# A change to a kernel

A Trainium2 kernel in raw Bass. Each change is traced through the code before it is run; then its result is given, and at the end why.

## The inputs

From the reference program:

~~~python
D_MODEL = 1024
BATCH = 1
SEQ = 128
DEPTH = 2
DEC_BATCH = 1
DEC_SEQ = 512
PAST_LEN = 128
GRID_W = 64
CHUNK = 128
N_MIXERS = 2
N_A = (DEPTH + 1) // 2
N_B = DEPTH // 2
A_HEADS = 4
A_DV = D_MODEL // A_HEADS
A_DK = A_DV // 2
A_IN = 2 * A_HEADS * A_DK + 2 * A_HEADS * A_DV + 4 * A_HEADS
A_FBIAS_LO = 3.0
A_FBIAS_HI = 6.0
B_HEADS = 8
B_DK = D_MODEL // B_HEADS
B_DV = 2 * D_MODEL // B_HEADS
B_IN = 2 * B_HEADS * B_DK + 2 * B_HEADS * B_DV
B_DECAY_BASE = 5.0
ROPE_BASE = 10000.0
D_FF = ((8 * D_MODEL // 3 + 127) // 128) * 128
CONV_W = 3
EPS = 1e-6
kernel_name = 'hybrid_mlstm_retention_diffusion_step'
F32 = jnp.float32
_drawn_inputs = setup_inputs
def setup_inputs(seed: int = 0) -> dict:
    key = jax.random.key(seed)
    ks = jax.random.split(key, 32)
    nrm = lambda k, shape, s: jax.random.normal(k, shape, F32) * s
    f_bias = jnp.linspace(A_FBIAS_LO, A_FBIAS_HI, A_HEADS, dtype=F32)
    b_gate = nrm(ks[10], (N_A, 4, A_HEADS), 0.1)
    b_gate = b_gate.at[:, 1].add(f_bias).at[:, 3].add(f_bias)
    decay = B_DECAY_BASE + jnp.arange(B_HEADS, dtype=F32) + nrm(ks[14], (N_B, 2, B_HEADS), 0.1)
    return {
        'x_prompt': nrm(ks[0], (BATCH, SEQ, D_MODEL), 1.0),
        'x_sample': nrm(ks[1], (DEC_BATCH, DEC_SEQ, D_MODEL), 1.0),
        'state_mlstm_C': nrm(ks[2], (DEC_BATCH, N_A, 2, A_HEADS, A_DK, A_DV), 0.5),
        'state_mlstm_n': nrm(ks[3], (DEC_BATCH, N_A, 2, A_HEADS, A_DK), 0.5),
        'state_mlstm_m': nrm(ks[4], (DEC_BATCH, N_A, 2, A_HEADS), 1.0),
        'state_ret_S': nrm(ks[5], (DEC_BATCH, N_B, 2, B_HEADS, B_DK, B_DV), 1.0),
        'c': nrm(ks[6], (DEC_BATCH, D_MODEL), 1.0),
        'c_ctx': nrm(ks[7], (D_MODEL,), 1.0),
        'norm_gain': 1.0 + nrm(ks[8], (DEPTH, 4, D_MODEL), 0.02),
        'ada_w': nrm(ks[9], (DEPTH, D_MODEL, 6 * D_MODEL), 0.5 * D_MODEL ** -0.5),
        'ada_b': nrm(ks[11], (DEPTH, 6 * D_MODEL), 0.1),
        'ml_w_in': nrm(ks[12], (N_A, D_MODEL, A_IN), D_MODEL ** -0.5),
        'ml_b_gate': b_gate,
        'ml_norm': 1.0 + nrm(ks[13], (N_A, A_HEADS, A_DV), 0.02),
        'ml_w_out': nrm(ks[15], (N_A, A_HEADS * A_DV, D_MODEL), (A_HEADS * A_DV) ** -0.5),
        'ret_w_in': nrm(ks[16], (N_B, D_MODEL, B_IN), D_MODEL ** -0.5),
        'ret_decay': decay,
        'ret_norm': 1.0 + nrm(ks[17], (N_B, B_HEADS, B_DV), 0.02),
        'ret_w_out': nrm(ks[18], (N_B, B_HEADS * B_DV, D_MODEL), (B_HEADS * B_DV) ** -0.5),
        'ffn_w_up': nrm(ks[19], (DEPTH, D_MODEL, 2 * D_FF), D_MODEL ** -0.5),
        'ffn_conv': nrm(ks[20], (DEPTH, CONV_W, 2 * D_FF), 0.5),
        'ffn_conv_b': nrm(ks[21], (DEPTH, 2 * D_FF), 0.02),
        'ffn_w_down': nrm(ks[22], (DEPTH, D_FF, D_MODEL), D_FF ** -0.5),
    }
def setup_inputs(seed=0):
    import zlib
    import numpy as np
    out = dict(_drawn_inputs(seed))
    spreads = {}
    factors = {'ml_norm': 7.803, 'ret_norm': 8.0, 'ffn_conv_b': 4.188}
    for name, (base, spread) in spreads.items():
        noise = np.random.default_rng([zlib.crc32(name.encode()), seed]).standard_normal(out[name].shape)
        drawn = base * np.exp(spread * noise) if base else spread * noise
        out[name] = __import__('jax').numpy.asarray(drawn.astype(out[name].dtype))
    for name, factor in factors.items():
        out[name] = (out[name] * factor).astype(out[name].dtype)
    return out
~~~

## The kernel

This version passes the check below. Parts that the changes do not touch are left out, as marked.

~~~python
from contextlib import ExitStack, contextmanager
import math
import numpy as np
import concourse.bass as bass
from concourse import mybir
F32 = mybir.dt.float32
F32R = mybir.dt.float32r
ACT = mybir.ActivationFunctionType
ALU = mybir.AluOpType
ds = bass.ds
P = 128
D_MODEL = 1024
# ... lines 13 to 15 left out
TOK = PROMPT + SAMPLE
# ... lines 17 to 59 left out
def hybrid_step(nc, x_prompt, x_sample, st_C, st_n, st_m, st_S, c_lat, c_ctx, norm_gain, ada_w, ada_b,
# ... lines 61 to 63 left out
    with ExitStack() as ctx:
        def sb(name, shape, stack=ctx, dt=F32):
            return stack.enter_context(nc.sbuf_tensor(name, shape, dt))
        def sem(name):
            return ctx.enter_context(nc.semaphore(name))
# ... lines 69 to 90 left out
        ident, mean_w, ones, add_rows = (common[:, 0:P], common[:, P:2 * P], common[:, 2 * P:3 * P],
# ... lines 92 to 157 left out
        for s in range(2):
            with ExitStack() as place:
                turn.append(sb(f"turn{s}", [P, UNIT], place))
            turn_low.append(sb(f"turn_low{s}", [P, UNIT], turn_mem, F32R))
# ... lines 162 to 180 left out
        PJ = ctx.enter_context(nc.psum_tensor("PJ", [P, 2, 2, 512], F32))
        AT = ctx.enter_context(nc.psum_tensor("AT", [P, 4, 512], F32))
        ATf = AT[:, :, :].rearrange("p b n -> p (b n)")
        def chunks(bank):
            return ATf[:, bank * 512:bank * 512 + TOK].rearrange("p (c l) -> p c l", l=P)
        mean_half = [AT[:, 2 + b, 0:HALF] for b in range(2)]
        rstd = ATf[:, 1024:1024 + TOK]
        lead_more = [AT[:, m::2, 0:HALF] for m in range(2)]
        ada_sums = AT[:, 1, :]
        ada_cols = AT[:, 0, :].rearrange("p (t j r) -> p j t r", t=4, j=4)
# ... lines 191 to 212 left out
        scaled_ready, u_ready, y_scaled, x_added = sem("scaled_ready"), sem("u_ready"), sem("y_scaled"), sem("x_added")
# ... lines 214 to 263 left out
        out_bank = [AT[:, 0, :], AT[:, 1, :], PJ[:, 0, 0, :], PJ[:, 0, 1, :], PJ[:, 1, 0, :], PJ[:, 1, 1, :], AT[:, 2, :],
                    AT[:, 3, :], AT[:, 0, :], AT[:, 1, :]]
        block = ctx.enter_context(nc.Block())
        @block.sync
        def _(sp):
            uses = [Tally() for _ in range(SLOTS)]
# ... lines 270 to 445 left out
        def _(pool):
# ... lines 447 to 562 left out
        def _(a):
# ... lines 564 to 566 left out
            outs = [Tally() for _ in range(SLOTS)]
            landed = [Tally() for _ in range(SLOTS)]
# ... lines 569 to 619 left out
            def y_half(gap, n, m, b, s):
                square_y(gap, n, PJ[:, s, b, 0:HALF])
                a.activation(uT[:, m, b * HALF:(b + 1) * HALF], PJ[:, s, b, 0:HALF], ACT.Copy).then_inc(pj_free[s], 1)
# ... lines 623 to 657 left out
            def start_row_out(c):
# ... lines 659 to 661 left out
                a.activation(ada_mem[:, c % 4, :], AT[:, c % 2, 0:2 * P], ACT.Copy).then_inc(
# ... lines 663 to 709 left out
            def gate_rows():
                a.wait_ge(ml_in, 16 * 10)
                banks = AT[:, 2:4, 0:HALF]
# ... lines 713 to 723 left out
            for layer in range(DEPTH):
# ... lines 725 to 735 left out
                def evac_qkv(first=False, after=None, led=False):
                    if first:
                        a.wait_ge(turned, turnn.add())
                    for t in range(4):
# ... lines 740 to 743 left out
                        else:
                            s = pj(t // 2)
                            a.activation(out, PJ[:, s, :, 0:HALF], ACT.Copy, scale=1.0 if t < 2 else DK ** -0.5
# ... lines 747 to 759 left out
                    for t in range(2 * CH):
                        s = pj(2 + t // CH)
                        a.activation(vt[:, t % CH, t // CH, 0:DV], PJ[:, s, 0, 0:DV], ACT.Copy).then_inc(pj_free[s], 1)
# ... lines 763 to 770 left out
                def evac_gate(t):
# ... lines 772 to 775 left out
                    a.activation(gt[:, t, :].rearrange("p (b t) -> p b t", b=2), PJ[:, s, :, 0:HALF],
# ... lines 777 to 781 left out
                if layer == 0:
                    for g in range(GROUPS[0]):
                        evac_qkv(g == 0)
                        if g == 0:
                            a.wait_ge(rowT_full, 1)
                            a.activation(eqcol[:, :, :].rearrange("p c r -> p (c r)"), AT[:, 3, 0:CH * 64], ACT.Exp
# ... lines 788 to 871 left out
                if layer == 0:
# ... lines 873 to 876 left out
                    for m in range(OUT0_FULL):
                        s = pj(0)
                        for b in range(2):
                            square_y(0, 2 * m + b, PJ[:, s, b, 0:HALF])
                        a.activation(uT[:, m, :].rearrange("p (b t) -> p b t", b=2), PJ[:, s, :, 0:HALF], ACT.Copy
# ... lines 882 to 920 left out
                def up_pair(t, tile, s_in, led=False):
                    for b in range(2):
# ... lines 923 to 928 left out
                        a.activation(conv[:, b, :].rearrange("p (b t) -> p b t", b=2),
                                     lead_more[b] if led else PJ[:, s, :, 0:HALF],
# ... lines 931 to 987 left out
        def _(v):
# ... lines 989 to 991 left out
            outs = [Tally() for _ in range(SLOTS)]
# ... lines 993 to 1005 left out
            def first_rstd():
                v.wait_ge(std_ready, stn.add())
                link(v.reciprocal(tok_rstd[:, :], tok_rstd[:, :]))
                v.tensor_tensor(diag[:, :, :], ident.unsqueeze(1).to_broadcast([P, CH, P]),
                                tok_rstd[:, :].unsqueeze(2).to_broadcast([P, CH, P]), ALU.mult).then_inc(diag_ready, 1)
                v.wait_ge(rstd_full, 1)
# ... lines 1012 to 1086 left out
            def start_modulate(c):
# ... lines 1088 to 1091 left out
                out = AT[:, c % 2, 2 * P + 4 * c:2 * P + 4 * c + 4]
# ... lines 1093 to 1119 left out
            v.memset(AT[:, 0:2, 0:2 * P], 0.0).then_inc(sums_zero, 1)
            s = pj_turned()
            v.tensor_copy(cols[:, :], PJ[:, s, :, :].rearrange("p b n -> p (b n)")[:, 0:COLS]).then_inc(pj_free[s], 1)
            for c in range(CH):
                s = pj_turned()
                v.tensor_copy(xT[:, :, c * P:(c + 1) * P], PJ[:, s, :, :].rearrange("p b (k t) -> p (b k) t", t=P)
                              ).then_inc(pj_free[s], 1)
            for layer in range(DEPTH):
                if layer == 0:
                    first_rstd()
# ... lines 1130 to 1182 left out
                    v.tensor_copy(bcol[:, :, :].rearrange("p c r -> p (c r)"), AT[:, 2, 0:CH * 64]).then_inc(bcol_ready, 1)
# ... lines 1184 to 1205 left out
                def ret_diagonal():
                    v.wait_ge(ret_exp, 3)
                    link(v.tensor_tensor(Dm[:, :, :], Dm[:, :, :], ident.unsqueeze(1).to_broadcast([P, B_HEADS, P]), ALU.add))
# ... lines 1209 to 1235 left out
                if layer == 0:
                    for h in range(A_HEADS):
# ... lines 1238 to 1280 left out
                        for d in range(2):
                            v.wait_ge(ds_full, 2 * h + d + 1)
                            ins = v.tensor_copy(Cout[:, d, :], AT[:, 0, 0:DV + 1])
                            if d == 1:
                                ins.then_inc(out_staged, 1)
                            for n in range(1, 4):
                                c = n if d == 0 else CH - n
                                ins = (v.scalar_tensor_tensor(Cst[:, d, n, :], Cst[:, d, n - 1, :],
                                                            wsdec[:, d, 1, c:c + 1], AT[:, n, 0:DV + 1],
# ... lines 1290 to 1295 left out
                        for c in range(CH):
                            b = 2 * (c % 2)
                            v.wait_ge(o_full, CH * h + c + 1)
                            den = AT[:, b:b + 2, DV]
# ... lines 1300 to 1302 left out
                            link(v.tensor_scalar(hn[:, c, :], AT[:, b, 0:DV], dn[:, 0:1], None, ALU.mult))
                            v.scalar_tensor_tensor(hn[:, c, :], AT[:, b + 1, 0:DV], dn[:, 1:2], hn[:, c, :],
# ... lines 1305 to 1310 left out
                else:
                    scnt, dcnt, ocnt, gcount, swn = (Tally() for _ in range(5))
# ... lines 1313 to 1427 left out
                def taps(t, b, led=False):
                    if led:
                        src, done = lead_more[b], lead_taps
                    else:
                        s = pjn.n % 2
                        pjn.add()
                        src, done = PJ[:, s, :, 0:HALF], pj_free[s]
# ... lines 1435 to 1458 left out
                def down_tile(m, slot):
                    s = pj(slot)
                    v.tensor_copy(uT[:, ds(m, 1), :].rearrange("p a (b t) -> p (a b) t", b=2), PJ[:, s, :, 0:HALF]
# ... lines 1462 to 1465 left out
                for kind, turns, first in FFN:
# ... lines 1467 to 1477 left out
                    else:
# ... lines 1479 to 1484 left out
                        else:
                            gap = 2 * layer + 1
                            for t in range(DOWN_HALF):
# ... lines 1488 to 1490 left out
                                v.tensor_tensor(y, PJ[:, s, b, 0:HALF], y, ALU.add).then_inc(pj_free[s], 1)
# ... lines 1492 to 1505 left out
        def _(pe):
            full = [Tally() for _ in range(SLOTS)]
            pjn, free = Tally(), [Tally(), Tally()]
            hrn, splits = Tally(), [Tally(), Tally()]
            scn, stc, qzn, hnn, ron = (Tally() for _ in range(5))
# ... lines 1511 to 1515 left out
            def pj_slot():
                s = pjn.n % 2
                pjn.add()
                pe.wait_ge(pj_free[s], free[s].now())
                free[s].add()
                return s
            def first_rstd():
                pe.wait_ge(diag_ready, 1)
                d = diag[:, :, :].rearrange("p c t -> p (c t)")
                pe.matmul(rstd[:, 0:512], ones, d[:, 0:512], start=True, stop=True)
                pe.matmul(rstd[:, 512:TOK], ones, d[:, 512:TOK], start=True, stop=True).then_inc(rstd_full, 1)
# ... lines 1527 to 1546 left out
            s = pj_slot()
            for n in range(5):
                ins = pe.transpose(PJ[:, s, n // 4, (n % 4) * P:(n % 4 + 1) * P], rows[:, n, :], ident)
# ... lines 1550 to 1552 left out
            def start_step(c):
# ... lines 1554 to 1556 left out
                for odd in range(2):
                    for j in range(4):
                        k = 2 * j + odd
                        w = 32 if k == 0 else 2
                        ins = pe.matmul(AT[32 * j:32 * j + w, c % 2, 0:2 * P], silu(k), rows_at[:, k, :, :],
                                        start=(odd == 0), stop=(odd == 1))
                ins.then_inc(start_made, 1)
            def start_turn(c):
                if c < KT - 1:
                    pe.wait_ge(start_row, c + 1)
                else:
                    pe.wait_ge(ada_row, 1)
                for b in range(2):
                    at = 2 * P + 4 * c + 2 * b
                    ins = pe.matmul(AT[:, c % 2, at:at + 2], ada_mem[:, c % 4, b * P:(b + 1) * P], add_rows, start=True, stop=True)
                ins.then_inc(start_turned if c < KT - 1 else ada_done, 1)
            def ada_out(j, k):
                return ada_sums[32 * j:32 * j + (32 if k == 0 else 2), :]
            def ada_step(part, k, slot, rows_at):
                unit(slot)
                for j in range(4):
                    ins = pe.matmul(ada_out(j, k), silu(k), rows_at[:, j * 512:(j + 1) * 512],
                                    start=(k == 0), stop=(k == KT - 1))
                ins.then_inc(made[slot], 1)
            def early_step(n, part, k):
                if k == 0:
                    pe.wait_ge(ada_row, part)
                pe.wait_ge(early_full[n % 2], 16 * (n // 2 + 1))
                rows_at = early[:, n % 2, :] if n < 2 * KT else h_units[:, n % 2, :] if n < TURN_N else turn[n % 2]
                for j in range(4):
                    ins = pe.matmul(ada_out(j, k), silu(k), rows_at[:, j * 512:(j + 1) * 512],
                                    start=(k == 0), stop=(k == KT - 1))
                ins.then_inc(early_made[n % 2], 1)
            def ada_turn(part):
                pe.wait_ge(ada_row, part + 1)
                pe.wait_ge(mod_ready, part)
                for t in range(4):
                    ins = pe.transpose(AT[:, 0, t * P:(t + 1) * P], ada_rows[:, t * P:(t + 1) * P], ident)
                ins.then_inc(ada_done, 1)
            def project_split(weights_high, weights_low, kts, at, step, high, low, s, source_ready=None):
                for k in range(kts):
                    if source_ready:
                        split, before = source_ready
                        pe.wait_ge(split, before + k + 1)
                    for n, (w, x) in enumerate(((weights_high, high), (weights_high, low), (weights_low, high))):
                        for b in range(2):
                            ins = pe.matmul(PJ[:, s, b, 0:HALF], w[:, at + k * step:at + k * step + P],
                                            x[:, k, b * HALF:(b + 1) * HALF],
                                            start=(k == 0 and n == 0), stop=(k == kts - 1 and n == 2))
                return ins
            def half_tile(weights_high, weights_low, kts, at, step, high, low, s, b, before=None, ks=None):
                for k in ks or range(kts):
                    if before:
                        before(k)
                    for n, (w, x) in enumerate(((weights_high, high), (weights_high, low), (weights_low, high))):
                        ins = pe.matmul(PJ[:, s, b, 0:HALF], w[:, at + k * step:at + k * step + P],
                                        x[:, k, b * HALF:(b + 1) * HALF],
                                        start=(k == 0 and n == 0), stop=(k == kts - 1 and n == 2))
                return ins
            def lead_tile(b, m, ks, out, high, low, ats, step):
                for k in ks:
                    at = ats[m] + k * step
                    for n, (w, x) in enumerate(((high, u_high), (high, u_low), (low, u_high))):
                        ins = pe.matmul(out, w[:, at:at + P], x[:, k, b * HALF:(b + 1) * HALF],
                                        start=(k == 0 and n == 0), stop=(k == KT - 1 and n == 2))
                return ins
            def lead_pair(gap, weights_high, weights_low, ats, step, slot, beside, between=None, more=None):
                slots = [pj_slot(), pj_slot()]
                for k in range(KT):
                    pe.wait_ge(ul_ready, u_count(gap, 0, k))
                    for m in range(2):
                        lead_tile(0, m, (k,), PJ[:, slots[m], 0, 0:HALF], weights_high, weights_low, ats, step)
                    if k == 0:
                        y_stat_last(gap)
                for k in range(KT):
                    x_stat_second(gap, k)
                    if beside:
                        beside(k)
                if between:
                    between()
                if more:
                    pe.wait_ge(l_split[1], splits[1].add())
                    for m in range(2):
                        lead_tile(0, m, range(KT), lead_more[m][:, 0, :], w_high[1], more, ats, step)
                for k in range(KT):
                    pe.wait_ge(ul_ready, u_count(gap, 1, k))
                    for m in range(2):
                        ins = lead_tile(1, m, (k,), PJ[:, slots[m], 1, 0:HALF], weights_high, weights_low, ats, step)
                        if k == KT - 1:
                            ins.then_inc(made[slot], 1)
# ... lines 1647 to 1652 stand in the diff
                for k in range(KT):
# ... lines 1654 to 1666 stand in the diff
                    for n, (w, x) in enumerate(((w_high[0], u_high), (w_high[0], u_low), (ring_low[0], u_high))):
                        for b in range(2):
                            ins = pe.matmul(PJ[:, s, b, 0:HALF], w[:, at:at + P], x[:, c, b * HALF:(b + 1) * HALF],
# ... lines 1670 to 1682 stand in the diff
                def gate_products():
                    pe.wait_ge(ml_in, 16 * 10)
                    for k in range(KT):
                        pe.wait_ge(u_ready, k + 1)
                        for b in range(2):
                            ins = pe.matmul(AT[:, 2 + b, 0:HALF], wg[:, k, :, :].rearrange("p b r -> p (b r)"),
                                            uT[:, k, b * HALF:(b + 1) * HALF], start=(k == 0), stop=(k == KT - 1))
                    ins.then_inc(turned, 1)
                def turn_gate_rows():
                    pe.wait_ge(rowb_ready, 1)
                    for n, row in enumerate((ri, rf)):
                        for c in range(CH):
                            ins = pe.transpose(AT[:, 2 + n, c * 64:(c + 1) * 64], row[:, c * P:(c + 1) * P], ident[0:64, 0:64])
                    ins.then_inc(rowT_full, 1)
                    pe.wait_ge(bcol_ready, 2)
                def split_unit(slot):
                    full[slot].add()
                    pe.wait_ge(l_split[slot % 2], splits[slot % 2].add())
                def project_unit(slot, m, source_ready=None):
                    s = pj_slot()
                    project_split(w_high[slot % 2], ring_low[slot], KT, m * P, 256, u_high, u_low, s,
                                  source_ready).then_inc(made[slot], 1)
                def project_piece(s, m, ks):
                    for k in ks:
                        for n, (w, x) in enumerate(((w_high[0], u_high), (w_high[0], u_low), (ring_low[0], u_high))):
                            for b in range(2):
                                ins = pe.matmul(PJ[:, s, b, 0:HALF], w[:, k * 256 + m * P:k * 256 + (m + 1) * P],
                                                x[:, k, b * HALF:(b + 1) * HALF],
                                                start=(k == 0 and n == 0), stop=(k == KT - 1 and n == 2))
                    if ks[-1] == KT - 1:
                        ins.then_inc(made[0], 1)
                def gate(t):
                    if t % 2 == 0:
                        split_unit(t // 2)
                    project_unit(t // 2, t % 2)
                def q_tile(m, source_ready=None):
                    if m == 0:
                        split_unit(0)
                    project_unit(0, m, source_ready)
                def kv(after=None, led=False):
                    if not led:
                        split_unit(1)
                        for m in range(2):
                            project_unit(1, m)
                            if after:
                                after(2 + m)
                    for hh in range(2):
                        split_unit(2 + hh)
                        for c in range(CH):
                            s = pj_slot()
                            for k in range(KT):
                                for n, (x, w) in enumerate(((u_high, w_high[hh]), (u_high, ring_low[2 + hh]),
                                                            (u_low, w_high[hh]))):
                                    ins = pe.matmul(PJ[:, s, 0, 0:DV], x[:, k, c * P:(c + 1) * P],
                                                    w[:, k * DV:(k + 1) * DV], start=(k == 0 and n == 0),
                                                    stop=(k == KT - 1 and n == 2))
                            ins.then_inc(made[2 + hh], 1)
                            if after:
                                after(4 + hh * CH + c)
                def scores(hh):
                    for c in range(CH):
                        pe.matmul(chunks(0)[:, c, :], qk[:, 2 + hh, c * P:(c + 1) * P], qk[:, hh, c * P:(c + 1) * P],
                                  start=True, stop=True)
                    for c in range(CH):
                        ins = pe.transpose(chunks(2)[:, c, :], qk[:, 2 + hh, c * P:(c + 1) * P], ident)
                    ins.then_inc(score_full, 1)
                def turn_back():
                    pe.wait_ge(hn_ready, hnn.add())
                    for vh in range(2):
                        for c in range(CH):
                            ins = pe.transpose(chunks(2 * vh)[:, c, :], hn[:, c, vh * P:(vh + 1) * P], ident)
                    ins.then_inc(ht_full, 1)
                out_slots = {}
                def out_ahead(*products):
                    for m, ks in products:
                        if m not in out_slots:
                            if m == 0:
                                unit(0)
                            out_slots[m] = pj_slot()
                        s = out_slots[m]
                        for k in ks:
                            for b in range(2):
                                ins = pe.matmul(PJ[:, s, b, 0:HALF], ring[0][:, (2 * k + m) * P:(2 * k + m + 1) * P],
# ... lines 1766 to 1768 left out
                def out_ahead_split(*products):
                    for m, ks in products:
                        if m not in out_slots:
                            split_unit(2 + m)
                            out_slots[m] = pj_slot()
                        for k in ks:
                            pe.wait_ge(htl_ready, KT + k + 1)
                            for n, (w, x) in enumerate(((w_high[m], h_both), (w_high[m], hT_low), (ring_low[2 + m], h_both))):
                                ins = pe.matmul(PJ[:, out_slots[m], 0, 0:HALF], w[:, k * P:(k + 1) * P], x[:, k, 0:HALF],
# ... lines 1778 to 1784 left out
                if layer == 0:
# ... lines 1786 to 1788 left out
                    for g in range(GROUPS[0]):
# ... lines 1790 to 1797 left out
                        for hh in range(2):
# ... lines 1799 to 1812 left out
                            if in_pieces:
                                if hh == 1:
                                    split_unit(0)
                                piece_slot = pj_slot()
# ... lines 1817 to 1822 left out
                            for d in range(2):
# ... lines 1824 to 1828 left out
                                for n in range(4):
                                    c = n if d == 0 or n == 0 else CH - n
                                    ins = pe.matmul(AT[:, n, 0:DV + 1], kz[d][:, c, :], vt[:, c, hh, :], start=True, stop=True)
# ... lines 1832 to 1838 left out
                            for c in range(CH):
                                if c >= 2:
                                    pe.wait_ge(o_free, CH * h + c - 1)
                                for d in range(2):
                                    o = AT[:, 2 * (c % 2) + d, 0:DV + 1]
# ... lines 1844 to 1909 left out
                if layer == 0:
# ... lines 1911 to 1921 left out
                    for t in range(2 * OUT0_HALF):
# ... lines 1923 to 1937 left out
                        half_tile(OUT0_HIGH[j], ring_low[j], KT, (m % 2) * P, 2 * P, h_both[:, 0:KT, :], h_both[:, KT:, :],
                                  pj_slot(), b, before).then_inc(made[j], 1)
# ... lines 1940 to 1950 left out
                else:
                    out_ahead_split((0, range(10, 2 * KT)), (1, range(10, 2 * KT)))
                    early_step(TURN_N, P_TURN, 0)
                    for u in range(2, 2 * KT):
# ... lines 1955 to 1972 left out
                        half_tile(w_high[j], low, 2 * KT, 0, P, h_both, hT_low, pj_slot(), b, before
# ... lines 1974 to 1978 left out
                for kind, turns, first in FFN:
                    out_per = 2 if kind == "up" else 1
                    def ffn_unit(j, source_ready=None):
                        pe.wait_ge(l_split[j], splits[j].add())
                        for b in range(out_per):
                            s = pj_slot()
# ... lines 1985 to 1989 left out
                    if kind == "down" and first > 0:
                        gap = 2 * layer + 1
                        first_slots = []
                        for ks in (range(HALVES[1] - 1), range(HALVES[1] - 1, HALVES[1])):
                            for t in range(2):
                                if ks[0] == 0:
                                    pe.wait_ge(l_split[t], splits[t].add())
                                    first_slots.append(pj_slot())
# ... lines 1998 to 2001 left out
                        for t in range(2, DOWN_HALF):
# ... lines 2003 to 2013 left out
                            half_tile(w_high[j], w_low[j], HALVES[1], 0, P, act_high, act_low, pj_slot(), b, before
# ... lines 2015 to 2031 left out
            def out_turn(n, k):
                c = OUT_ORDER[n][0]
                ins = pe.transpose(out_bank[n][:, (k % 4) * P:(k % 4 + 1) * P], xT[:, k, c * P:(c + 1) * P], ident)
# ... lines 2035 to 2057 left out
def shape_constants():
    one = np.arange(P)
    common = np.concatenate([np.eye(P), np.full((P, P), 1.0 / D_MODEL), np.ones((P, P)),
# ... lines 2061 to 2086 left out
def kernel(**inputs):
# ... lines 2088 to 2092 left out
    for name, a in {**given, **{"k_" + n: a for n, a in shape_constants().items()}}.items():
        arrays[f"in_{name}"] = a
        args.append(nc.dram_tensor(f"in_{name}", a.shape, mybir.dt.from_np(a.dtype), kind="ExternalInput").ap())
    for i, shape in enumerate(_OUTS):
        args.append(nc.dram_tensor(f"out_{i}", shape, F32, kind="ExternalOutput").ap())
    args.append(nc.dram_tensor("x_saved_dram", (P, KT, TOK), F32, kind="Internal").ap())
# ... lines 2099 to 2101 left out
~~~

## The check

Each version is built for the chip and then run in the instruction-level simulator with its race detector on. The run must end, and the outputs must be finite and agree with the reference within bounds. A version can fail by a data race, a semaphore race, a deadlock, NaN or inf, wrong values, a read of memory that it has not written, or a refusal by the build. The simulator fills memory that was never written with NaN and refuses most reads of bytes that still belong to an earlier tile.

## Change 1, to the kernel above

~~~diff
--- before.py
+++ after.py
@@ -1647,6 +1647,9 @@
                 if more:
                     for m in range(2):
                         lead_tile(1, m, range(KT), lead_more[m][:, 1, :], w_high[1], more, ats, step).then_inc(made[1], 1)
+            def keep_busy(n):
+                for _ in range(n):
+                    pe.matmul(PJ[:, start_slots[0], 0, 0:P], ident, ones, start=True, stop=True)
             for c in range(CH):
                 pe.wait_ge(x_in[c], 16)
                 s = pj_slot()
@@ -1654,13 +1657,13 @@
                     ins = pe.transpose(PJ[:, s, k // 4, (k % 4) * P:(k % 4 + 1) * P], xin[:, c, k * P:(k + 1) * P], ident)
                 ins.then_inc(turned, 1)
             pe.wait_ge(silu_ready, 2)
-            start_slots = []
+            start_slots = [pj_slot()]
             pe.wait_ge(sums_zero, 1)
             def start_tiles(c):
                 if c == 0:
                     full[0].add()
                     pe.wait_ge(l_split[0], splits[0].add())
-                    start_slots.extend((pj_slot(), pj_slot()))
+                    start_slots.append(pj_slot())
                 pe.wait_ge(ul_ready, c + 1)
                 for m, s in enumerate(start_slots):
                     at = c * 256 + m * P
@@ -1670,13 +1673,15 @@
                                             start=(c == 0 and n == 0), stop=(c == KT - 1 and n == 2))
                     if c == KT - 1:
                         ins.then_inc(made[0], 1)
+            keep_busy(10)
+            first_rstd()
             for c in range(KT):
                 start_step(c)
-                if c == 0:
-                    first_rstd()
                 if c >= 2:
                     start_tiles(c - 2)
                 start_turn(c)
+                if c < 2:
+                    keep_busy((13, 6)[c])
             start_tiles(KT - 2)
             start_tiles(KT - 1)
             for layer in range(DEPTH):
~~~

### Trace

1. The hunks, in order.
- Hunk 1 adds `keep_busy(n)`: n matmuls of `ident` by `ones` into `PJ[:, start_slots[0], 0, 0:P]`, with no semaphore.
- Hunk 2 takes the first of the two start slots early, before the `sums_zero` wait. `start_tiles(0)` then appends only the second.
- Hunk 3 adds `keep_busy(10)`, moves `first_rstd()` from after `start_step(0)` to before it, and adds 13 and 6 dummy matmuls after `start_turn(0)` and `start_turn(1)`.

2. Slot numbers. PE takes one slot for `rows` (pjn 0, slot 0). TOK is 128+512=640, so CH is 5, and the chunk transposes take pjn 1..5, which are slots 1,0,1,0,1. The new `start_slots = [pj_slot()]` takes pjn 6, slot 0. The append in `start_tiles(0)` takes pjn 7, slot 1. Does anything take a slot between them? `first_rstd`, `start_turn` and `keep_busy` call no `pj_slot`, and `start_step`'s printed matmuls go to AT; three of its lines are left out. The sequence starting at pjn 6 was 0,1 before and is 0,1 now, so `enumerate(start_slots)` still gives m=0 slot 0 and m=1 slot 1. The consumers' alternation stays in step.

3. Slot 0's free count. Earlier users of slot 0 are `rows`, chunk 1 and chunk 3, three in all. Each is released by a DVE copy ending in `.then_inc(pj_free[s], 1)`: one for `cols`, and one each for the `xT` chunks. The count required is the one the old call required, because no other use of slot 0 came between. Can this earlier wait block? DVE runs `v.memset(...).then_inc(sums_zero, 1)`, then `cols`, then the five chunk copies, all of which depend only on PE transposes already issued. Nothing there waits for a start product, so the wait is met.

4. Race on PJ slot 0, bank 0. The last reader before the filler is DVE's copy of chunk 3, and its completion increments `pj_free[0]`, which PE waited on. DVE may still be copying chunk 4 from slot 1. PJ is `[P, 2, 2, 512]` in fp32, so each (s, b) is 2 KiB, one bank, and slot 1 occupies other banks than (0,0). No two engines are in bank (0,0) together.

5. Do the fillers destroy an accumulation? `start_tiles(c - 2)` first runs at c=2. Trip c=0: `start_step(0)`, `start_turn(0)`, 13 fillers. Trip c=1: `start_step(1)`, `start_turn(1)`, 6 fillers. Trip c=2: `start_step(2)`, `start_tiles(0)`, `start_turn(2)`, no filler because of `if c < 2`. Trip c=7 and the two tail calls also add none. All 29 fillers precede the first real product in that bank.

6. Does filler data leak into the product? The first product has `start=(c == 0 and n == 0)` with c=0, n=0, so it clears the bank's written bits and overwrites columns 0:320. The Trainium skill's PSUM page says the clear covers the whole bank over the quadrants written, and here M is 128, so all four. Later n=1 and n=2 products add to that. Both writers are TensorE, whose matmuls complete in program order by the tensor engine page. The 128 filler columns are therefore overwritten, and no reader exists until `made[0]`, incremented at c=KT-1.

7. Filler operands. `ident` and `ones` are `common[:, 0:P]` and `common[:, 2 * P:3 * P]`, both fp32 [128,128] in SBUF; the output is 128 fp32 columns in one PSUM bank. That is legal, and `ones` was already a stationary operand in `rstd`. Are the bytes of `ones` loaded before the first filler? `ident` was used by the transposes of `rows`, and one host array `common` holds all parts. The load and PE's wait for it are left out. If the load were split by columns, `ones` would have lost the ordering through `diag_ready`. The printed lines show one tensor and one constant array, but cannot fully exclude a split.

8. `first_rstd` early. It waits `diag_ready >= 1`, then writes `rstd`, ATf columns 1024..1663: bank 2 in full and 128 columns of bank 3. Who else is there? The memset touches `AT[:, 0:2, ...]`, and `start_step(c)` and `start_turn(c)` use banks `c % 2`, which are 0 and 1. `gate_products` uses banks 2 and 3 only in layer 0, later on PE. DVE reads `rstd` after `rstd_full`, as before. The bank sets stay disjoint, so `start_step(0)` beside DVE's read of banks 2 and 3 is safe.

9. Can the move close a cycle? PE no longer supplies `start_made` = 1 before waiting for `diag_ready`. DVE makes `diag` inside its own `first_rstd`, called first in layer 0 after the `xT` copies, and needs `std_ready`. DVE's call stands before the parts of layer 0 that could consume start columns, and nothing printed between the copies and that call waits for `start_turned`. So the DVE side is open.

10. The ACT side. `std_ready` comes from ACT, and `start_row_out(0)` on ACT reads `AT[:, 0, 0:2 * P]`, which needs the start product. If ACT ran `start_row_out(0)` before the operation incrementing `std_ready`, PE would wait on DVE, DVE on ACT, and ACT on PE. That order is left out. What is visible: `tok_rstd` is a per-token column with no printed dependence on the ada products, and `silu_ready >= 2` was already passed by PE. No printed line shows the cycle; it remains the main open risk.

11. DMA side. The early wait delays `start_step(0)` and so any buffer release behind `start_made`. `diag` depends on `x_in` data and constants; PE had already waited for all `x_in[c]` in its chunk loop. The needed tokens have arrived before the new block point, so a held row buffer cannot starve `diag` of x.

12. `start_row` waits. `start_turn(0)` waits `start_row >= 1`, which follows `start_step(0)` in both versions. Fillers after `start_turn(0)` and `start_turn(1)` wait on nothing and increment nothing, so the totals of `start_made`, `start_turned`, `made[0]` and `rstd_full` are unchanged.

13. Python names. `keep_busy` reads `start_slots` when called, and the first call stands after `start_slots = [pj_slot()]`. `first_rstd` is PE's own function, defined earlier. It is still called exactly once, so `rstd_full` reaches 1.

14. Weighing. The riskiest new access is the filler write into PJ slot 0 bank 0; it is closed ahead by `pe.wait_ge(pj_free[s], free[s].now())` and behind by `start=(c == 0 and n == 0)`. Remaining doubts are ACT's unseen order around `std_ready`, which would give a deadlock, and less so the unseen load of `ones`. The forecast is a pass, with deadlock as the likeliest alternative.

Verdict before the run: it passes the check (chance of passing: 83 in 100).

### Result

The version passed the check. It also gave the right result on a Trainium2 chip.

## Why change 1 passed

A near version failed with a data race:

~~~text
PsumBankConflict: PSUM bank conflict (core 0): PE WRITE(AT) and the earlier DVE READ(AT) both use PSUM bank 7, partitions 0-31, and nothing orders them: the earlier instruction is DVE instruction #13 and engine PE is only synchronized with DVE instructions through #10.
Prior Instruction I-3098 : DVE TensorTensor out=[dt.float32@x_norm_set+5760:[[10240, 128], [1, 640]]] in=[dt.float32@xT_set+640:[[5120, 128], [1, 640]], dt.float32@AT_set+1024:[[2048, 128], [1, 640]]] op=AluOpType.mult  update:S[scaled_ready]++1
[cut]
~~~

From that version to this one:

~~~diff
--- before.py
+++ after.py
@@ -1650,5 +1650,5 @@
             def keep_busy(n):
                 for _ in range(n):
-                    pe.matmul(AT[:, 3, 2 * P:3 * P], ident, ones, start=True, stop=True)
+                    pe.matmul(PJ[:, start_slots[0], 0, 0:P], ident, ones, start=True, stop=True)
             for c in range(CH):
                 pe.wait_ge(x_in[c], 16)
@@ -1658,5 +1658,5 @@
                 ins.then_inc(turned, 1)
             pe.wait_ge(silu_ready, 2)
-            start_slots = []
+            start_slots = [pj_slot()]
             pe.wait_ge(sums_zero, 1)
             def start_tiles(c):
@@ -1664,5 +1664,5 @@
                     full[0].add()
                     pe.wait_ge(l_split[0], splits[0].add())
-                    start_slots.extend((pj_slot(), pj_slot()))
+                    start_slots.append(pj_slot())
                 pe.wait_ge(ul_ready, c + 1)
                 for m, s in enumerate(start_slots):
~~~

The change could break most easily at the new filler matmuls. They signal nothing, and the 19 issued after `first_rstd()` can run while DVE still reads `rstd`.

The near version sent them to `AT[:, 3, 2 * P:3 * P]`, columns 256:384 of AT's bank 3. `rstd` is `ATf[:, 1024:1024 + TOK]`, which is all of AT bank 2 and columns 0:128 of bank 3. The message shows DVE #13 reading `AT_set+1024` over 640 columns, with PE synchronized with DVE only through #10. It names PSUM bank 7, which fits AT's last bank. The columns are disjoint but the bank is the same. The PSUM page gives the rule: engines must be ordered by bank and quadrant, not by address.

This version writes `PJ[:, start_slots[0], 0, 0:P]`. `start_slots = [pj_slot()]` runs `pe.wait_ge(pj_free[s], free[s].now())` first. Slot 0's earlier uses are `rows`, chunk 1 and chunk 3, and each DVE copy increments `pj_free`, so DVE has left that bank. The next reader of slot 0 waits for the finished product.

All 29 fillers (10 + 13 + 6) precede `start_tiles(0)`. Its `start=(c == 0 and n == 0)` clears the written bits and overwrites columns 0:320.

The trace in hindsight. The forecast was right. Steps 4 to 6 decided it: the `pj_free` wait orders the fillers after DVE's copy of chunk 3, and the start flag discards their data. Step 8 gave the bank map of `rstd` (columns 1024 to 1663, AT banks 2 and 3) that explains the near version's message. 

Steps 7, 9 and 10 rested partly on left-out lines. The clean run settles their doubts: ACT's order around `std_ready` closes no cycle, and `ones` is loaded before the first filler. The chip's right result agrees.

To carry over. When unsignalled dummy matmuls are added to keep TensorE busy, check which engine last used and may still use that whole PSUM bank, not only those columns, and which wait orders it. Check also that the first real product there clears and overwrites what they left.
